# A change to a kernel

A Trainium2 kernel in raw Bass for eight cores. Each change is traced through the code before it is run; then its result is given, and at the end why.

## The inputs

From the reference program:

~~~python
D_MODEL = 1024
BATCH = 1
SEQ = 2048
DEPTH = 1
DN_HEADS = 4
DN_HEAD_DIM = 128
DN_WIDTH = DN_HEADS * DN_HEAD_DIM
CONV_WIDTH = 4
CHUNK = 64
DA_HEADS = 4
DA_QK_DIM = 64
DA_V_DIM = 2 * DA_QK_DIM
DA_WIDTH = DA_HEADS * DA_V_DIM
DA_QK_WIDTH = DA_HEADS * 2 * DA_QK_DIM
LAYER_INDEX = 0
LAMBDA_INIT = 0.8 - 0.6 * math.exp(-0.3 * LAYER_INDEX)
Q_BLOCK = 128
EPS = 1e-6
NEG_INF = -1e30
IN_SPLITS = (3 * DN_WIDTH, DN_WIDTH, DN_HEADS, DN_HEADS,
             DA_QK_WIDTH, DA_QK_WIDTH, DA_WIDTH, DA_WIDTH,
             D_MODEL, D_MODEL)
N_IN = sum(IN_SPLITS)
IN_SPLIT_IDX = [int(i) for i in np.cumsum(IN_SPLITS)[:-1]]
kernel_name = "hybrid_gdn_diffattn_gated_merge"
_drawn_inputs = setup_inputs
def setup_inputs(seed: int = 0) -> dict:
    key = jax.random.key(seed)
    ks = jax.random.split(key, 20)
    nrm = lambda k, shape, s: jax.random.normal(k, shape, jnp.float32) * s
    dt = jnp.exp(jax.random.uniform(ks[5], (DN_HEADS,), jnp.float32,
                                    math.log(1e-3), math.log(1e-1)))
    return {
        "x": nrm(ks[0], (BATCH, SEQ, D_MODEL), 1.0),
        "norm_w": 1.0 + nrm(ks[1], (D_MODEL,), 0.02),
        "w_in": nrm(ks[2], (D_MODEL, N_IN), D_MODEL ** -0.5),
        "conv_w": nrm(ks[3], (CONV_WIDTH, 3 * DN_WIDTH), CONV_WIDTH ** -0.5),
        "a_log": jnp.log(jax.random.uniform(ks[4], (DN_HEADS,), jnp.float32, 1.0, 16.0)),
        "dt_bias": dt + jnp.log(-jnp.expm1(-dt)),
        "dn_norm_w": 1.0 + nrm(ks[6], (DN_HEAD_DIM,), 0.02),
        "q_norm_w": 1.0 + nrm(ks[7], (DA_QK_DIM,), 0.02),
        "k_norm_w": 1.0 + nrm(ks[8], (DA_QK_DIM,), 0.02),
        "lambda_q1": nrm(ks[9], (DA_QK_DIM,), 0.1),
        "lambda_k1": nrm(ks[10], (DA_QK_DIM,), 0.1),
        "lambda_q2": nrm(ks[11], (DA_QK_DIM,), 0.1),
        "lambda_k2": nrm(ks[12], (DA_QK_DIM,), 0.1),
        "da_norm_w": 1.0 + nrm(ks[13], (DA_V_DIM,), 0.02),
        "w_out_a": nrm(ks[14], (DN_WIDTH, D_MODEL), DN_WIDTH ** -0.5),
        "w_out_b": nrm(ks[15], (DA_WIDTH, D_MODEL), DA_WIDTH ** -0.5),
        "w_out": nrm(ks[16], (D_MODEL, D_MODEL), D_MODEL ** -0.5),
    }
def setup_inputs(seed=0):
    import zlib
    import numpy as np
    out = dict(_drawn_inputs(seed))
    spreads = {}
    factors = {'norm_w': 3.575,
     'dn_norm_w': 27.694,
     'q_norm_w': 8.0,
     'k_norm_w': 8.0,
     'lambda_q1': 28.768,
     'lambda_k1': 43.231,
     'lambda_k2': 34.456,
     'da_norm_w': 35.109,
     'lambda_q2': 8.0}
    for name, (base, spread) in spreads.items():
        noise = np.random.default_rng([zlib.crc32(name.encode()), seed]).standard_normal(out[name].shape)
        drawn = base * np.exp(spread * noise) if base else spread * noise
        out[name] = __import__('jax').numpy.asarray(drawn.astype(out[name].dtype))
    for name, factor in factors.items():
        out[name] = (out[name] * factor).astype(out[name].dtype)
    return out
~~~

## The kernel

This version passes the check below. Parts that the changes do not touch are left out, as marked.

~~~python
from contextlib import ExitStack
import numpy as np
import concourse.bass as bass
from concourse import mybir
F32 = mybir.dt.float32
F32R = mybir.dt.float32r
BF16 = mybir.dt.bfloat16
ALU = mybir.AluOpType
ACT = mybir.ActivationFunctionType
AX_X = mybir.AxisListType.X
P = 128
CORES = 8
D_MODEL = 1024
SEQ = 2048
OWN = SEQ // CORES
HEADS = 4
HEAD = 128
QK = 64
WIDTH = HEADS * HEAD
KT = D_MODEL // P
TT = SEQ // P
OT = OWN // P
NB = 512
# ... lines 24 to 27 left out
CHAN_RAW = 3
CHAN_FIRST = (WIDTH, WIDTH + P)
COL_AB = 4 * WIDTH
COL_Q = COL_AB + 2 * HEADS
COL_K = COL_Q + WIDTH
COL_V = COL_K + WIDTH
# ... lines 34 to 39 left out
def split3(nc, out, w_hi, w_lo, x_hi, x_lo, first, last):
    nc.tensor.matmul(out, w_hi, x_hi, start=first, stop=False)
    nc.tensor.matmul(out, w_hi, x_lo, start=False, stop=False)
    return nc.tensor.matmul(out, w_lo, x_hi, start=False, stop=last)
class Constants:
    MADE = ("ident", "tri_incl", "ident_b")
    def __init__(self, nc, k, ins, ctx):
        self.nc, self.k, self.ins = nc, k, ins
        sem = lambda n: ctx.enter_context(nc.semaphore("const_" + n))
        self.s_norm, self.s_cols, self.s_query = sem("norm_loaded"), sem("columns_loaded"), sem("query_column_scaled")
        self.s_fill, self.s_made = sem("filled"), sem("made")
# ... lines 51 to 74 left out
class Stored:
    def __init__(self, nc, ctx):
        sem = lambda n: ctx.enter_context(nc.semaphore("stored_" + n))
        self.norm, self.v, self.convs = ([sem(f"{n}{i}") for i in range(2)] for n in ("keys_queries", "values", "convs"))
        self.rows = [sem(f"rows{i}") for i in range(4)]
        self.norm_end, self.v_end = [(TT + OT) // 2 * 32] * 2, [TT // 2 * 16] * 2
# ... lines 81 to 83 left out
class Decay:
    V = ("bias", "neg", "abs", "max0", "one_plus", "g_pos", "g", "b_plus", "beta")
    A = ("exp_a", "exp_abs", "exp_b", "ln", "eg", "erest", "elast")
    def __init__(self, nc, k, ins, ctx, ps):
        self.nc, self.k, self.ins, self.ps = nc, k, ins, ps
        sem = lambda n: ctx.enter_context(nc.semaphore("dc_" + n))
        sb = lambda n, s: ctx.enter_context(nc.sbuf_tensor("dc_" + n, s, F32))
        self.a_log, self.dt_b = sb("a_log", [P, HEADS]), sb("dt_bias", [P, HEADS])
        self.y, self.ab, self.e, self.eb, self.half = (sb(n, [P, HEADS, TT]) for n in ("y", "abs", "e", "eb", "half"))
        self.ones, self.gt = sb("ones", [P, P]), k.gt
        self.s_ld, self.s_v, self.s_a, self.s_mm, self.s_m = (sem(n) for n in ("loaded", "vector_done", "scalar_done", "summed", "masks"))
# ... lines 95 to 159 left out
def phase_attn_proj(nc, k, ins, h_hi, h_lo, w_in, q_s, k_s, v_s):
# ... lines 161 to 163 left out
    PIECE = 2
    PIECES = KT // PIECE
    RING = 4
    LOGITS = 2 * HEADS
    VW = LOGITS + WIDTH
    VH = VW // 2
    DECAY_TILE = TT + 2
    V_, K_, Q_ = range(3)
# ... lines 172 to 175 left out
    with ExitStack() as ctx:
        const = Constants(nc, k, ins, ctx)
        sem = lambda n: ctx.enter_context(nc.semaphore("ap_" + n))
        sb = lambda n, s, d=F32: ctx.enter_context(nc.sbuf_tensor("ap_" + n, s, d))
        w_raw = k.w_stage[:, 0:KT * VW].rearrange("p (j c n) -> p j c n", j=PIECES, c=PIECE)
        w_hi, w_lo = sb("w_hi", [P, KT, VW], F32R), sb("w_lo", [P, KT, VW], F32R)
# ... lines 182 to 189 left out
        ps = ctx.enter_context(nc.psum_tensor("ap_ps", [P, RING, NB], F32))
# ... lines 191 to 193 left out
        s_whi, s_wlo = sem("w_hi_ready"), sem("w_lo_ready")
# ... lines 195 to 206 left out
        cols = {K_: COL_K, V_: COL_V, Q_: COL_Q}
# ... lines 208 to 216 left out
        def _(sp):
            def load_w(cat):
                for j in range(PIECES):
                    rows = slice(j * PIECE, (j + 1) * PIECE)
                    if cat:
                        sp.wait_ge(s_wlo, (cat - 1) * PIECES + j + 1)
                    at = LOGITS if cat == V_ else 0
# ... lines 224 to 344 left out
        def _(dve):
# ... lines 346 to 363 left out
            def x_lo(t):
                for b in range(TB):
                    dve.wait_ge(s_xhi, t * TB + b + 1)
                    for i in range(CB):
                        c = b * CB + i
                        h = h_hi[:, c, t * P:(t + 1) * P].bitcast(F32)
                        last = nc.vector.scalar_tensor_tensor(h_lo[:, c, t * P:(t + 1) * P], psT[:, b, i * P:(i + 1) * P],
# ... lines 371 to 415 left out
        def _(pe):
# ... lines 417 to 435 left out
            for n, (cat, t) in enumerate(tiles):
                rows = slice(t * P, (t + 1) * P)
# ... lines 438 to 468 left out
def phase_chan_proj(nc, k, h_hi, h_lo, w_in, a_s, qa_s, z_s, g_s):
# ... lines 470 to 472 left out
    RAW, RING, ROWS = CHAN_RAW, 2, 4
    LAG = 2
# ... lines 475 to 484 left out
    turns = []
# ... lines 486 to 499 left out
    for u, turn in enumerate(turns):
        turn.at = u
# ... lines 502 to 507 left out
    with ExitStack() as ctx:
        sem = lambda n: ctx.enter_context(nc.semaphore("cp_" + n))
        sb = lambda n, s, d=F32: ctx.enter_context(nc.sbuf_tensor("cp_" + n, s, d))
# ... lines 511 to 520 left out
        ps = ctx.enter_context(nc.psum_tensor("cp_ps", [P, BANKS * NB], F32))
# ... lines 522 to 524 left out
        s_whi, s_wlo, s_mm = sem("w_hi_ready"), sem("w_lo_ready"), sem("projected")
# ... lines 526 to 533 left out
        def bank(turn, back=0, start=0):
            at = turn.lead - back + start
# ... lines 536 to 541 left out
        def _(sp):
# ... lines 543 to 551 left out
            for u in range(len(turns) + LAG + 1):
# ... lines 553 to 555 left out
                done = turns[u - LAG - 1] if LAG + 1 <= u else None
# ... lines 557 to 739 left out
class Steps:
    def __init__(self, names):
        self.names = names
        self.per_pass = len(names)
    def after(self, passes, name):
        return passes * self.per_pass + self.names.index(name) + 1
def phase_delta(nc, k, ins, a_s, qa_s, z_s, q_s, k_s, v_s):
    Q = NB // P
    PASSES, LAST = TG, TG - 1
    GROUPS = 2
    PER = PASSES // GROUPS
    OWN0 = Q - OT
    STREAMS = range(HEADS)
    PK = HEADS * Q
    GK = PER * PK
    BLK = 32
    HALF = P // 2
    STEPS = BLK - 2
# ... lines 758 to 764 left out
    at = lambda t, i: t // Q % PER * PK + i * Q + t % Q
    own = lambda t: t >= TT - OT
    with ExitStack() as ctx:
        sem = lambda n: ctx.enter_context(nc.semaphore("dl_" + n))
        sb = lambda n, s, d=F32: ctx.enter_context(nc.sbuf_tensor("dl_" + n, s, d))
# ... lines 770 to 772 left out
        K, KT_ = sb("K", [P, PASSES, HEADS, Q, P]), sb("KT", [P, PASSES, HEADS, Q, P])
        V = sb("V", [P, PER, HEADS, Q, P])
        early = k.early_loads
# ... lines 776 to 801 left out
        s_rows, s_in, s_sub, s_fwd, s_out = sem("rows_gathered"), sem("blocks_in"), sem("blocks_started"), sem("substituted"), sem("blocks_out")
# ... lines 803 to 806 left out
        s_ks, s_r, s_pv, s_vn, s_ps, s_S = sem("keys_state"), sem("residual"), sem("new_values"), sem("new_values_copied"), sem("state_product"), sem("state_added")
# ... lines 808 to 811 left out
        rows = lambda ap, n=Q: ap[:, None, :].to_broadcast([P, n, P])
        cols = lambda ap, n=Q: ap[:, :, None].to_broadcast([P, n, P])
# ... lines 814 to 857 left out
        def _(pool):
# ... lines 859 to 862 left out
            def decay_own_keys():
                for i in STREAMS:
                    pool.wait_ge(s_tk, upto(LAST, i))
                    keys = K[:, LAST, i, OWN0:Q]
# ... lines 867 to 967 left out
        def _(dve):
# ... lines 969 to 980 left out
            def blocks_in(g):
                dve.wait_ge(s_rows, (g + 1) * PER * (P // BLK))
                nc.vector.transpose(A[:, :, :], rows_in[:, :, :].rearrange("p k i -> p i k")).then_inc(s_in, 1)
                dve.wait_ge(s_in, g + 1)
                nc.vector.tensor_scalar(T[:, :, :], A[:, :, :], -1.0, None, ALU.mult).then_inc(s_sub, 1)
# ... lines 986 to 988 left out
            def substitute(g, j):
# ... lines 990 to 993 left out
                nc.vector.tensor_tensor(part, A[:, j + 1:BLK, j:j + 1].to_broadcast(shape), T[:, j:j + 1, 0:j].to_broadcast(shape), ALU.mult).then_inc(s_fwd, 1)
                dve.wait_ge(s_fwd, before + 1)
                nc.vector.tensor_tensor(T[:, j + 1:BLK, 0:j], T[:, j + 1:BLK, 0:j], part, ALU.subtract).then_inc(s_fwd, 1)
            def blocks_out(g):
                dve.wait_ge(s_fwd, 2 * (g + 1) * STEPS)
# ... lines 999 to 1010 left out
            def residual(t):
                n, q = t // Q, t % Q
                dve.wait_ge(s_v[n], HEADS * 16)
                for i in STREAMS:
                    dve.wait_ge(s_ks, t * HEADS + i + 1)
                    v = V[:, n % PER, i, q, :]
                    nc.vector.scalar_tensor_tensor(v, bankKS(i), neg_eg[:, i, t:t + 1], v, ALU.mult, ALU.add).then_inc(s_r, 1)
            def state(t):
                for i in STREAMS:
                    dve.wait_ge(s_ps, t * HEADS + i + 1)
                    nc.vector.scalar_tensor_tensor(S[:, i], S[:, i], k.elast[:, i, t:t + 1], bankS(i), ALU.mult, ALU.add).then_inc(s_S, 1)
# ... lines 1022 to 1045 left out
            for t in range(EARLY, TT):
                residual(t)
                state(t)
                if t == LAST * Q + 1:
                    for i in STREAMS:
                        dve.wait_ge(s_aqk, i + 1)
                        nc.vector.tensor_tensor(flat(AT[:, i]), psB[i][:, 0:OWN], flat(DI[:, i]), ALU.mult).then_inc(s_at, 1)
            for i in STREAMS:
# ... lines 1054 to 1056 left out
                nc.vector.tensor_scalar(ss[:, i], ss[:, i], 1.0 / HEAD, EPS, ALU.mult, ALU.add).then_inc(s_ms, 1)
            for i in STREAMS:
                dve.wait_ge(s_rr, i + 1)
                nc.vector.tensor_tensor(on[:, i], oS[:, i], cols(rr[:, i], OT), ALU.mult).then_inc(s_on, 1)
            for i in STREAMS:
                dve.wait_ge(s_to, i + 1)
                dve.wait_ge(s_q, 2 * HEADS * 16)
                nc.vector.scalar_tensor_tensor(flat(oz[:, i]), psA[i][:, 0:OWN], dnw[:, 0:1], flat(Z[:, i]), ALU.mult, ALU.mult).then_inc(s_oz, 1)
            dve.wait_ge(early.s_b, 16)
            nc.vector.tensor_copy(early.bias[:, :], bias_in).then_inc(early.s_bias, 1)
        @block.tensor
        def _(pe):
# ... lines 1069 to 1140 left out
            def state(t):
                n, q = t // Q, t % Q
                g = group(n)
                for i in STREAMS:
                    if t == 0:
                        pe.wait_ge(s_state, 1)
                    else:
                        pe.wait_ge(s_S, t * HEADS - HEADS + i + 1)
                    nc.tensor.matmul(bankKS(i), KT_[:, n, i, q, :], S[:, i], start=True, stop=True).then_inc(s_ks, 1)
                for i in STREAMS:
# ... lines 1151 to 1154 left out
                    nc.tensor.matmul(bankV(i), Y[g][:, at(t, i), :], V[:, n % PER, i, q, :], start=True, stop=True).then_inc(s_pv, 1)
# ... lines 1156 to 1188 left out
            pe.wait_ge(s_S, EARLY * HEADS)
# ... lines 1190 to 1197 left out
class Early:
    HALF_KEYS = SEQ // 2
    def tiles(self, nc, all_phases, ctx):
        sb = lambda n, s, d=F32R: ctx.enter_context(nc.sbuf_tensor("early_" + n, s, d, side="right"))
        with ExitStack() as before:
            dl = lambda n, s: before.enter_context(nc.sbuf_tensor("dl_" + n, s, F32, side="right"))
# ... lines 1204 to 1213 stand in the diff
        self.s_k = [[sem(f"k{h}_half{x}_loaded") for x in range(2)] for h in range(HEADS)]
        self.s_q, self.s_b, self.s_bias, self.s_v = sem("q_loaded"), sem("bias_loaded"), sem("bias_copied"), [sem("v_loaded0"), sem("v_loaded1")]
    def load_keys(self, sp, k_s, h, tile):
        for x in range(2):
            keys = slice(x * self.HALF_KEYS, (x + 1) * self.HALF_KEYS)
            for part in range(2):
                sp.dma_start(tile[part * QK:(part + 1) * QK, :, keys].bitcast(F32),
                             k_s[part, h][:, keys].rearrange("(c r) t -> r c t", c=2)).then_inc(self.s_k[h][x], 16)
    def load_values(self, sp, v_s, h, tile):
        sp.dma_start(tile, v_s[:, h * HEAD:(h + 1) * HEAD].rearrange("(t p) n -> p t n", p=P)).then_inc(self.s_v[h % 2], 16)
    def load_queries(self, sp, q_s):
        for part, tile in ((0, self.q), (1, self.q_low)):
            for half in range(2):
                for c in range(2):
                    sp.dma_start(tile[half * QK:(half + 1) * QK, :, c, :].bitcast(F32),
                                 q_s[part, :, c * QK:(c + 1) * QK, :].rearrange("h r t -> r h t")).then_inc(self.s_q, 16)
# ... lines 1230 to 1243 stand in the diff
        name, row = self.ROWS[j]
        sp.dma_start(self.rows[:, j % self.RAW, :], ins[name][row * P:(row + 1) * P, :]).then_inc(self.s_rows[j % self.RAW], 16)
    def load_gates(self, sp, g_s, n):
        both = g_s.rearrange("(b n) p t -> n p b t", b=2)[n]
        sp.dma_start(self.gates[:, n % self.GATES], both).then_inc(self.s_gates[n % self.GATES], 16)
def phase_attention(nc, k, ins, q_s, k_s, v_s, z_s, g_s):
    GB = OT
    STEPS = HEADS * GB
    LAG = 6
    EBUF = 3
# ... lines 1254 to 1257 left out
    cu = lambda b, c: sum(chunks(x) for x in range(b)) + c
    CU = cu(STEPS, 0)
    CHUNKS = [(b, c) for b in range(STEPS) for c in range(chunks(b))]
    GROUPS = STEPS // GB
    S_RING, A_RING, W_RING, O_RING, G_RING = 2, 2, 4, 1, 2
    turns = []
# ... lines 1264 to 1266 left out
        turns.append(dict(main=t if t < CU else None, tail=t - LAG if t >= LAG else None, step=t // per,
                          begins=t % per == 0, ends=t % per == per - 1, out=None, group={}))
    for y in range(CU, CU + 10):
        turns.append(dict(main=None, tail=y, step=None, begins=False, ends=False, out=None, group={}))
    due = []
    for turn in turns:
# ... lines 1273 to 1282 left out
        if turn["step"] is not None:
# ... lines 1284 to 1287 left out
    tails = {t["tail"]: i for i, t in enumerate(turns) if t["tail"] is not None}
    GROUP_TURN = dict(clamp=0, squares=1, mean=2, normalise=4, transpose=5, gate=6, split=7)
    for b in range(STEPS):
        i = tails[cu(b, chunks(b) - 1) + 2] + 1
        turns[i]["out"] = b
# ... lines 1293 to 1298 stand in the diff
    OVERFLOW = float(np.finfo(np.float32).max) * SHRINK * SHRINK
    CLAMP = 1.92e19
    with ExitStack() as ctx:
# ... lines 1302 to 1308 stand in the diff
        Z = sb("Z", [P, 2, GB, P])
        E = sb("E", [P, EBUF, 2, SEQ])
# ... lines 1311 to 1313 left out
        oacc, sq, oz = sb("oacc", [P, G_RING, GB, HEAD]), sb("sq", [P, GB, HEAD]), sb("oz", [P, GB, P])
        o_hi, o_lo = (lambda g: k.ahead.o[:, g, 0, :]), (lambda g: k.ahead.o[:, g, 1, :])
        ss, r, fits = sb("ss", [P, GB]), sb("r", [P, GB]), sb("fits", [P, GB])
        neg = sb("neg", [P, P], BF16)
        negf = E[:, EBUF - 1, 0, 0:P]
# ... lines 1319 to 1325 stand in the diff
        s_z = [sem("z_loaded0"), sem("z_loaded1")]
        s_q, s_k, s_v, s_bias = early.s_q, early.s_k, early.s_v, early.s_bias
        s_c, s_cst, s_lam, s_lamx = sem("constants_loaded"), sem("mask_made"), sem("lambda_step"), sem("lambda_exp")
        s_S, s_mx, s_ex = sem("scores"), sem("chunk_max"), sem("chunk_exp")
        s_fc, s_f, s_sc, s_cb = sem("factor_step"), sem("factor_exp"), sem("scaled"), sem("combined")
        s_tr, s_ev, s_pv, s_os = sem("weights_transposed"), sem("weights_evacuated"), sem("values_added"), sem("block_out")
# ... lines 1332 to 1337 stand in the diff
            def load_z(h):
                sp.dma_start(Z[:, h % 2].rearrange("p q t -> p (q t)"), z_s[HEADS + h]).then_inc(s_z[h % 2], 16)
            for j, name in enumerate(("lambda_q1", "lambda_k1", "lambda_q2", "lambda_k2")):
                sp.dma_start(lam_in[:, j, :], ins[name].rearrange("(o d) -> o d", o=1).to_broadcast([P, QK])).then_inc(s_c, 16)
            with nc.allow_non_contiguous_dma(reason="one weight per partition, once"):
                sp.dma_start(danw[:, :], ins["da_norm_w"].rearrange("(p o) -> p o", o=1)).then_inc(s_c, 16)
            early.load_values(sp, v_s, 1, V[1])
            load_z(0)
            load_z(1)
            early.load_keys(sp, k_s, 2, keys2)
            for row in range(k.ahead.RAW):
                k.ahead.load_row(sp, ins, row)
            for h in range(HEADS):
                if h + 2 < HEADS:
                    if h == 0:
                        sp.wait_ge(s_S, 2 * cu(GB, 0))
                        early.load_keys(sp, k_s, HEADS - 1, early.keys[0])
                    sp.wait_ge(s_pv, W_RING + cu(GB * (h + 1), 0))
                    early.load_values(sp, v_s, h + 2, V[h % 2])
                if h == 1:
                    for n in range(k.ahead.GATES):
                        k.ahead.load_gates(sp, g_s, n)
# ... lines 1360 to 1365 stand in the diff
            pool.wait_ge(s_cst, 1)
            nc.gpsimd.affine_select(out=negf, in_=negf, compare_op=ALU.is_ge, fill=NEG, base=0,
# ... lines 1368 to 1372 left out
            def scale(y):
                b, c = CHUNKS[y]
                s, cols = b % EBUF, slice(c * NB, c * NB + width(b, c))
                if c == 0:
                    pool.wait_ge(s_fc, FC.after(b, "F0"))
                nc.gpsimd.tensor_tensor(E[:, s, 0, cols], E[:, s, 0, cols], F[:, s, 0, c:c + 1].to_broadcast([P, width(b, c)]),
                                        ALU.mult).then_inc(s_sc, 1)
            def rstd(g):
                pool.wait_ge(s_ms, g + 1)
                nc.gpsimd.tensor_tensor(r[:, :], ss[:, :], k.minus_half[:, 0:GB], ALU.pow).then_inc(s_r, 1)
            def out_lo(g):
                pool.wait_ge(s_ohi, g + 1)
                nc.gpsimd.tensor_tensor(o_lo(g), oz[:, :, :].rearrange("p q t -> p (q t)"), o_hi(g).bitcast(F32),
                                        ALU.subtract).then_inc(s_olo, 1)
# ... lines 1387 to 1394 left out
        def _(act):
            act.sem_inc(s_ex, 2 * S_RING)
# ... lines 1397 to 1405 left out
            def exps(x):
                b, c = CHUNKS[x]
                if c == 0:
                    act.wait_ge(s_tr, 1 + cu(max(b - EBUF + 1, 0), 0))
                act.wait_ge(s_mx, x + 1)
                for comp in range(2):
                    nc.scalar.activation(E[:, b % EBUF, comp, c * NB:c * NB + width(b, c)], psS[:, x % S_RING, comp, 0:width(b, c)],
                                                ACT.Exp, bias=negm[:, b % EBUF, comp, c:c + 1], accum_out=l[:, b % EBUF, comp, c:c + 1]).then_inc(s_ex, 1)
            def evacuate(y):
# ... lines 1415 to 1417 left out
                nc.scalar.activation(aT[:, y % W_RING, 0:n, :], psA[:, y % A_RING, 0:n, :], ACT.Copy).then_inc(s_ev, 1)
            def squares(g):
                act.wait_ge(s_cl, g + 1)
                nc.scalar.activation(sq[:, :, :], sq[:, :, :], ACT.Square, scale=SHRINK).then_inc(s_sq, 1)
# ... lines 1422 to 1427 stand in the diff
                if turn["tail"] is not None and 0 <= turn["tail"] - 1 < CU:
                    evacuate(turn["tail"] - 1)
                if turn["main"] is not None:
                    exps(turn["main"])
                if turn is turns[2]:
# ... lines 1433 to 1438 stand in the diff
        def _(dve):
            def lambda_sums():
                dve.wait_ge(s_c, 5 * 16)
                nc.vector.tensor_tensor(lam_p[:, :, :], lam_in[:, 0::2, :], lam_in[:, 1::2, :], ALU.mult).then_inc(s_lam, 1)
                dve.wait_ge(s_lam, 1)
                nc.vector.tensor_reduce(lam_s[:, :], lam_p[:, :, :], AX_X, ALU.add).then_inc(s_lam, 1)
                nc.vector.tensor_scalar(danw[:, :], danw[:, :], 1.0 - LAMBDA_INIT, None, ALU.mult).then_inc(s_lam, 1)
            def lambda_weight():
                dve.wait_ge(s_lamx, 1)
                nc.vector.tensor_tensor(coef[:, 1:2], lam_s[:, 1:2], lam_s[:, 0:1], ALU.subtract).then_inc(s_lam, 1)
# ... lines 1449 to 1453 left out
            def maxima(x):
                b, c = CHUNKS[x]
                dve.wait_ge(s_S, 2 * (x + 1))
                nc.vector.tensor_reduce(negm[:, b % EBUF, :, c], psS[:, x % S_RING, :, 0:width(b, c)], AX_X,
                                        ALU.max, negate=True).then_inc(s_mx, 1)
            def factor_step(name, b):
                s, n, p = b % EBUF, chunks(b), b
                wide = lambda ap: ap[:, s, :, None].to_broadcast([P, 2, n])
                if name == "M":
                    dve.wait_ge(s_mx, cu(b + 1, 0))
                    nc.vector.tensor_reduce(M[:, s, :], negm[:, s, :, 0:n], AX_X, ALU.min).then_inc(s_fc, 1)
                if name == "fl":
                    dve.wait_ge(s_f, 2 * (p + 1))
                    dve.wait_ge(s_ex, 2 * (S_RING + cu(b + 1, 0)))
                    nc.vector.tensor_tensor(fl[:, s, :, 0:n], f[:, s, :, 0:n], l[:, s, :, 0:n], ALU.mult).then_inc(s_fc, 1)
# ... lines 1469 to 1474 left out
                if name == "F0":
                    dve.wait_ge(s_fc, FC.after(p, "rL"))
                    nc.vector.tensor_scalar(F[:, s, 0, 0:n], f[:, s, 0, 0:n], rL[:, s, 0:1], None, ALU.mult).then_inc(s_fc, 1)
                if name == "F1":
                    nc.vector.tensor_scalar(F[:, s, 1, 0:n], f[:, s, 1, 0:n], rL[:, s, 1:2], coef[:, 1:2], ALU.mult, ALU.mult).then_inc(s_fc, 1)
            def combine(y):
                b, c = CHUNKS[y]
                s, cols = b % EBUF, slice(c * NB, c * NB + width(b, c))
# ... lines 1483 to 1485 left out
                nc.vector.scalar_tensor_tensor(E[:, s, 0, cols], E[:, s, 1, cols], F[:, s, 1, c:c + 1], E[:, s, 0, cols],
                                               ALU.mult, ALU.add).then_inc(s_cb, 1)
            def block_out(b):
# ... lines 1489 to 1491 left out
                dve.wait_ge(s_pv, W_RING + cu(b + 1, 0))
                nc.vector.tensor_copy(oacc[:, g % G_RING, b % GB, :], psO[:, b % O_RING, 0:HEAD]).then_inc(s_os, 1)
            def clamp(g):
                dve.wait_ge(s_os, O_RING + GB * g + GB)
                nc.vector.tensor_scalar(sq[:, :, :], oacc[:, g % G_RING], CLAMP, -CLAMP, ALU.min, ALU.max).then_inc(s_cl, 1)
            def mean(g):
# ... lines 1498 to 1505 left out
                nc.vector.tensor_scalar(ss[:, :], ss[:, :], 1.0 / (HEAD * SHRINK * SHRINK), EPS, ALU.mult, ALU.add).then_inc(s_ms, 1)
            def normalise(g):
                n = g
                dve.wait_ge(s_r, 1 + n + 1)
                nc.vector.tensor_tensor(fits[:, :], fits[:, :], r[:, :], ALU.mult).then_inc(s_rf, 1)
                dve.wait_ge(s_rf, n + 1)
                nc.vector.tensor_tensor(oacc[:, g % G_RING], oacc[:, g % G_RING], fits[:, :, None].to_broadcast([P, GB, HEAD]), ALU.mult).then_inc(s_on, 1)
            def gate(g):
                n = g
                dve.wait_ge(s_ot, G_RING + n + 1)
# ... lines 1516 to 1521 stand in the diff
                if turn["main"] is not None:
                    maxima(turn["main"])
                if turn is turns[2]:
                    lambda_sums()
                if turn is turns[3]:
# ... lines 1527 to 1529 left out
                if turn["tail"] is not None and turn["tail"] < CU:
                    combine(turn["tail"])
                for name, b in turn["factor_after_combine"]:
                    factor_step(name, b)
# ... lines 1534 to 1539 stand in the diff
            pe.wait_ge(s_q, QUERY_DMAS * 16)
            pe.sem_inc(s_tr, 1)
            pe.sem_inc(s_pv, W_RING)
            pe.sem_inc(s_ot, G_RING)
            def scores(x):
                b, c = CHUNKS[x]
                h, w = head(b), width(b, c)
                if b % GB == 0 and c % 2 == 0:
                    pe.wait_ge(s_k[h][c // 2], KEY_DMAS * 16)
                keys = slice(c * NB, c * NB + w)
# ... lines 1550 to 1553 left out
                for comp in range(2):
                    out = psS[:, x % S_RING, comp, 0:w]
                    pe.wait_ge(s_ex, 2 * (x) + comp + 1)
# ... lines 1557 to 1560 left out
                    nc.tensor.matmul(out, q_low[:, h, comp, qcol], kk[h][:, comp, keys], start=False, stop=True).then_inc(s_S, 1)
# ... lines 1562 to 1580 left out
            def out_transpose(g):
                pe.wait_ge(s_on, g + 1)
                pe.wait_ge(s_oz, 1 + g)
# ... lines 1584 to 1589 stand in the diff
                    scores(turn["main"] + 1)
                if turn["tail"] is not None and 0 <= turn["tail"] - 2 < CU:
                    values(turn["tail"] - 2)
                if turn["tail"] is not None and turn["tail"] < CU:
# ... lines 1594 to 1599 stand in the diff
    NT = D_MODEL // P
    TILES = TC // P
    HALVES = D_MODEL // NB
    UNITS = TILES * HALVES
# ... lines 1604 to 1620 stand in the diff
        s_mm, s_add, s_st = sem("out_projected"), sem("residual_added"), sem("stored")
# ... lines 1622 to 1644 stand in the diff
            sp.wait_ge(s_st, TILES * 16)
        @block.gpsimd
        def _(pool):
            def merge(n):
                pool.wait_ge(s_t, n + 1)
# ... lines 1650 to 1693 stand in the diff
                dve.wait_ge(s_mm, u + 1)
# ... lines 1695 to 1727 stand in the diff
    scratch = lambda name, shape: nc.dram_tensor(name, shape, F32, kind="Internal").ap()
    q_s = scratch("q_s", (2, HEADS, P, OWN))
    k_s = scratch("k_s", (2, HEADS, P, SEQ))
    v_s = scratch("v_s", (SEQ, WIDTH))
    a_s = scratch("a_s", (2 * HEADS, SEQ, HEAD))
    qa_s = scratch("qa_s", (HEADS, OWN, HEAD))
    z_s = scratch("z_s", (2 * HEADS, P, OWN))
    g_s = scratch("g_s", (2 * D_MODEL // P, P, OWN))
    with ExitStack() as ctx:
        sb = lambda n, s, d=F32: ctx.enter_context(nc.sbuf_tensor(n, s, d))
# ... lines 1738 to 1748 left out
        k.early_loads = Early()
        k.early_loads.semaphores(nc, ctx)
# ... lines 1751 to 1754 left out
        sb = lambda n, s, d=F32: masks.enter_context(nc.sbuf_tensor(n, s, d))
        k.gt, k.not_up_b = sb("gt", [P, P]), sb("not_up_b", [P, NB // P, P], BF16)
        with ExitStack() as pc:
            sb = lambda n, s, d=F32: pc.enter_context(nc.sbuf_tensor(n, s, d))
            h_hi, h_lo = sb("h_hi", [P, KT, SEQ], F32R), sb("h_lo", [P, KT, SEQ], F32R)
            k.w_stage = sb("w_stage", [P, KT * (WIDTH + 2 * HEADS)])
            k.chan_raw = k.w_stage[:, 0:CHAN_RAW * KT * P].rearrange("p (i c n) -> p i c n", i=CHAN_RAW, c=KT)
            phase_attn_proj(nc, k, ins, h_hi, h_lo, ins["w_in"], q_s, k_s, v_s)
            phase_chan_proj(nc, k, h_hi, h_lo, ins["w_in"], a_s, qa_s, z_s, g_s)
        early_tiles = ExitStack()
# ... lines 1765 to 1771 stand in the diff
_WEIGHTS = ['norm_w', 'w_in', 'conv_w', 'a_log', 'dt_bias', 'dn_norm_w', 'q_norm_w', 'k_norm_w', 'lambda_q1',
            'lambda_k1', 'lambda_q2', 'lambda_k2', 'da_norm_w', 'w_out_a', 'w_out_b', 'w_out']
def kernel(**inputs):
# ... lines 1775 to 1782 left out
    for core in range(CORES):
        ahead = SEQ - OWN * (core + 1)
# ... lines 1785 to 1789 left out
    ins = {name: nc.dram_tensor("in_" + name, a.shape, _mybir.dt.from_np(a.dtype), kind="ExternalInput").ap()
# ... lines 1791 to 1795 left out
~~~

## The check

Each version is built for the chip and then run in the instruction-level simulator with its race detector on. The run must end, and the outputs must be finite and agree with the reference within bounds. A version can fail by a data race, a semaphore race, a deadlock, NaN or inf, wrong values, a read of memory that it has not written, or a refusal by the build. The simulator fills memory that was never written with NaN and refuses most reads of bytes that still belong to an earlier tile. The race detector takes semaphore waits and drains, with what follows from them, as order. Queue order serves between TensorE's matmuls and transposes, except in the row-tile case below; on another engine it does not order a compute instruction's write after an earlier compute instruction's read, whatever the distance. It also counts as data races, when nothing orders them, two engines on one PSUM bank and 32-partition quadrant, reads included; two matmuls from different row tiles of one tiling mode into one bank and quadrant; and two Pool instructions in which different Q7 cores both read or both write the same 16 partitions, the cores being counted from each operand's start partition. A wait on an engine's compute instruction covers its earlier compute instructions. Most reads of SBUF or PSUM bytes last written under another tensor's name are refused, padding included.

## Change 1, to the kernel above

~~~diff
--- before.py
+++ after.py
@@ -1204,10 +1204,11 @@
             gk, blk = 2 * HEADS * TT // 4, 32
             self.dl_levels = dl("Yc", [P, gk, blk]), dl("T5", [P, 2, gk * blk // 2])
             self.dl = dl("Y0", [P, gk, P]), dl("LT1", [P, gk, P]), dl("X", [P, gk, P // 2]),                 *(dl(n, [P, gk, blk]) for n in ("rows", "Xc", "A", "T"))
-        self.o_delta = all_phases.enter_context(nc.sbuf_tensor("early_o_delta", [P, HEADS, 2, OWN], F32R, side="right"))
-        self.keys = [sb("keys0", [P, 2, SEQ]), sb("keys1", [P, 2, SEQ])]
+        lasting = lambda n, s, d=F32R: all_phases.enter_context(nc.sbuf_tensor("early_" + n, s, d, side="right"))
+        self.o_delta = lasting("o_delta", [P, HEADS, 2, OWN])
+        self.keys = [lasting("keys0", [P, 2, SEQ]), lasting("keys1", [P, 2, SEQ])]
+        self.q, self.q_low = lasting("q", [P, HEADS, 2, OWN]), lasting("q_low", [P, HEADS, 2, OWN])
         self.values = sb("values", [P, TT, HEAD], F32)
-        self.q, self.q_low = sb("q", [P, HEADS, 2, OWN]), sb("q_low", [P, HEADS, 2, OWN])
         self.bias = sb("bias", [P, SEQ], BF16)
     def semaphores(self, nc, ctx):
         sem = lambda n: ctx.enter_context(nc.semaphore("early_" + n))
@@ -1230,14 +1231,21 @@
     def load_bias(self, sp, key_bias, bias_in):
         sp.dma_start(bias_in, key_bias.to_broadcast([P, SEQ])).then_inc(self.s_b, 16)
 class Ahead:
-    RAW, GATES = 8, 4
+    RAW, GATES, BRANCH = 8, 4, WIDTH // P
     ROWS = [(name, j) for name, n in (("w_out_a", WIDTH // P), ("w_out_b", WIDTH // P), ("w_out", D_MODEL // P)) for j in range(n)]
-    def __init__(self, nc, ctx):
+    def __init__(self, nc, ctx, early):
         sb = lambda n, s, d=F32: ctx.enter_context(nc.sbuf_tensor("ahead_" + n, s, d))
         sem = lambda n: ctx.enter_context(nc.semaphore("ahead_" + n))
         self.rows = sb("rows", [P, self.RAW, D_MODEL])
         self.o = sb("o", [P, HEADS, 2, OWN], F32R)
         self.gates = sb("gates", [P, self.GATES, 2, OWN])
+        self.keys2 = sb("keys2", [P, 2, SEQ], F32R)
+        rows = lambda tile: tile[:, :, :].rearrange("p a (b d) -> p (a b) d", d=D_MODEL)
+        low = [tile[:, :, :, :].rearrange("p h c t -> p (h c t)").rearrange("p (r d) -> p r d", d=D_MODEL) for tile in (early.q, early.q_low)]
+        self.branch_hi = lambda b, c, cols=slice(0, D_MODEL): rows(early.keys[1 - b])[:, c, cols]
+        self.branch_lo = lambda b, c, cols=slice(0, D_MODEL): low[c // 2][:, c % 2, cols] if b else rows(self.keys2)[:, c, cols]
+        self.psum = ctx.enter_context(nc.psum_tensor("ahead_psum", [P, 4, NB], F32))
+        self.branch_a = lambda n: self.psum[:, n // 2, n % 2 * OWN:(n % 2 + 1) * OWN]
         self.s_rows = [sem(f"row{i}_loaded") for i in range(self.RAW)]
         self.s_gates = [sem(f"gates{i}_loaded") for i in range(self.GATES)]
     def load_row(self, sp, ins, j):
@@ -1293,6 +1301,18 @@
         if b % GB == GB - 1:
             for name, late in GROUP_TURN.items():
                 turns[i + late]["group"][name] = b // GB
+    BRANCH = k.ahead.BRANCH
+    drain = CU
+    for turn in turns:
+        turn["high"], turn["low"], turn["branch"] = [], [], []
+    for j in range(BRANCH):
+        at = [i for i, turn in enumerate(turns) if turn["step"] == STEPS - BRANCH + j and turn["main"] is not None]
+        turns[at[2]]["high"].append(j)
+        turns[drain + 3 + j]["high"].append(BRANCH + j)
+        turns[drain + 1 + j]["low"].append(j)
+        turns[drain + 6 + j // 2]["low"].append(BRANCH + j)
+    for n in range(KT):
+        turns[drain + 5 + n]["branch"].append(n)
     FC = Steps(("M", "fl", "L", "rL", "F0", "F1"))
     KEY_DMAS, QUERY_DMAS = 2, 8
     SHRINK = 2.0 ** -4
@@ -1302,7 +1322,7 @@
         sem = lambda n: ctx.enter_context(nc.semaphore("at_" + n))
         sb = lambda n, s, d=F32: ctx.enter_context(nc.sbuf_tensor("at_" + n, s, d))
         early = k.early_loads
-        keys2 = sb("keys2", [P, 2, SEQ], F32R)
+        keys2 = k.ahead.keys2
         kk = [early.keys[0], early.keys[1], keys2, early.keys[0]]
         V = [early.values[:, :, :], sb("V", [P, TT, HEAD])[:, :, :]]
         q, q_low, bias = early.q, early.q_low, early.bias
@@ -1319,7 +1339,7 @@
         lam_in, lam_p = (E[:, EBUF - 1, 1, a * QK:b * QK].rearrange("p (j d) -> p j d", d=QK) for a, b in ((0, 4), (4, 6)))
         lam_s, coef = sb("lam_s", [P, 2]), sb("coef", [P, 2])
         danw = sb("danw", [P, 1])
-        psS = ctx.enter_context(nc.psum_tensor("at_psS", [P, S_RING, 2, NB], F32))
+        psS = k.ahead.psum[:, :, :].rearrange("p (s c) n -> p s c n", c=2)
         psA = ctx.enter_context(nc.psum_tensor("at_psA", [P, A_RING, 4, P], F32))
         psO = ctx.enter_context(nc.psum_tensor("at_psO", [P, O_RING, NB], F32))
         psT = ctx.enter_context(nc.psum_tensor("at_psT", [P, GB, P], F32))
@@ -1332,6 +1352,7 @@
         s_cl, s_rf = sem("clamped"), sem("rstd_masked")
         s_sq, s_msum, s_ms, s_r, s_on, s_ot, s_oz = sem("squared"), sem("summed"), sem("mean"), sem("rstd"), sem("normed"), sem("out_transposed"), sem("gated")
         s_ohi, s_olo = sem("out_hi"), sem("out_lo")
+        s_whi, s_wlo = sem("branch_weights_hi"), sem("branch_weights_lo")
         block = ctx.enter_context(nc.Block())
         @block.sync
         def _(sp):
@@ -1360,6 +1381,9 @@
                 if 1 <= h < HEADS - 1:
                     sp.wait_ge(s_oz, 1 + h)
                     load_z(h + 1)
+            for j in range(2 * BRANCH):
+                sp.wait_ge(s_wlo, j + 1)
+                k.ahead.load_row(sp, ins, k.ahead.RAW + j)
         @block.gpsimd
         def _(pool):
             nc.gpsimd.memset(negf, 0.0).then_inc(s_cst, 1)
@@ -1422,6 +1446,13 @@
             def out_hi(g):
                 act.wait_ge(s_oz, 1 + g + 1)
                 nc.scalar.activation(o_hi(g), oz[:, :, :].rearrange("p q t -> p (q t)"), ACT.Copy).then_inc(s_ohi, 1)
+            def row_hi(j):
+                if j == 0:
+                    act.wait_ge(s_S, 2 * cu(2 * GB, 0))
+                if j == BRANCH:
+                    act.wait_ge(s_S, 2 * CU)
+                act.wait_ge(k.ahead.s_rows[j], 16)
+                nc.scalar.activation(k.ahead.branch_hi(j // BRANCH, j % BRANCH), k.ahead.rows[:, j, :], ACT.Copy).then_inc(s_whi, 1)
             for turn in turns:
                 if turn["begins"] and 1 <= turn["step"] <= STEPS:
                     factor_exp(turn["step"] - 1)
@@ -1433,6 +1464,8 @@
                     lambda_exp()
                 if "squares" in turn["group"]:
                     squares(turn["group"]["squares"])
+                for j in turn["high"]:
+                    row_hi(j)
                 if "split" in turn["group"]:
                     out_hi(turn["group"]["split"])
         @block.vector
@@ -1516,6 +1549,13 @@
                 dve.wait_ge(s_z[g % 2], (g // 2 + 1) * 16)
                 dve.wait_ge(s_olo, 1 + n)
                 nc.vector.scalar_tensor_tensor(oz[:, :, :], psT[:, :, :], danw[:, 0:1], Z[:, g % 2], ALU.mult, ALU.mult).then_inc(s_oz, 1)
+            def row_lo(j):
+                if j == 0:
+                    dve.wait_ge(s_S, 2 * CU)
+                b, c = j // BRANCH, j % BRANCH
+                dve.wait_ge(s_whi, j + 1)
+                nc.vector.tensor_tensor(k.ahead.branch_lo(b, c), k.ahead.rows[:, j, :], k.ahead.branch_hi(b, c).bitcast(F32),
+                                        ALU.subtract).then_inc(s_wlo, 1)
             for turn in turns:
                 if turn["out"] is not None:
                     block_out(turn["out"])
@@ -1534,6 +1574,8 @@
                 for name, run in (("clamp", clamp), ("mean", mean), ("normalise", normalise), ("gate", gate)):
                     if name in turn["group"]:
                         run(turn["group"][name])
+                for j in turn["low"]:
+                    row_lo(j)
         @block.tensor
         def _(pe):
             pe.wait_ge(s_bias, 1)
@@ -1584,6 +1626,15 @@
                 for j in range(GB):
                     last = nc.tensor.transpose(psT[:, j, :], oacc[:, g % G_RING, j, :], k.ident[:, :])
                 last.then_inc(s_ot, 1)
+            def branch(n):
+                if n == 0:
+                    pe.wait_ge(s_ex, 2 * (S_RING + CU))
+                    pe.wait_ge(s_wlo, BRANCH)
+                o = k.early_loads.o_delta
+                cols = slice(n * P, (n + 1) * P)
+                for c in range(BRANCH):
+                    split3(nc, k.ahead.branch_a(n), k.ahead.branch_hi(0, c, cols), k.ahead.branch_lo(0, c, cols),
+                           o[:, c, 0, :], o[:, c, 1, :], c == 0, c == BRANCH - 1)
             scores(0)
             for turn in turns:
                 if turn["main"] is not None and turn["main"] + 1 < CU:
@@ -1594,6 +1645,8 @@
                     transpose(turn["tail"])
                 if "transpose" in turn["group"]:
                     out_transpose(turn["group"]["transpose"])
+                for n in turn["branch"]:
+                    branch(n)
 def phase_output(nc, k, ins, g_s, out):
     TC = OWN
     KA = WIDTH // P
@@ -1604,17 +1657,19 @@
     RING, RAW = Ahead.GATES, Ahead.RAW
     ROWS = Ahead.ROWS
     PIECES = len(ROWS)
-    on_pool = lambda j: j < RAW and j % 3 == 2
+    FIRST = 2 * KA
+    on_pool = lambda j: j in (FIRST + 2, FIRST + 5)
     with ExitStack() as ctx:
         sem = lambda n: ctx.enter_context(nc.semaphore("out_" + n))
         sb = lambda n, s, d=F32: ctx.enter_context(nc.sbuf_tensor("out_" + n, s, d))
-        w_hi, w_lo = sb("w_hi", [P, PIECES, D_MODEL], F32R), sb("w_lo", [P, PIECES, D_MODEL], F32R)
-        y, y_hi, y_lo = sb("y", [P, 2, TC]), sb("y_hi", [P, NT, TC], F32R), sb("y_lo", [P, NT, TC], F32R)
+        w_hi, w_lo = sb("w_hi", [P, NT, D_MODEL], F32R), sb("w_lo", [P, NT, D_MODEL], F32R)
+        y = sb("y", [P, 2, TC])
+        y_hi, y_lo = (k.ahead.keys2[:, half, :].rearrange("p (n t) -> p n t", t=TC) for half in range(2))
         raw = lambda j: k.ahead.rows[:, j % RAW, :]
         xt = raw
-        o, gates = (k.early_loads.o_delta, k.ahead.o), k.ahead.gates
-        psY = ctx.enter_context(nc.psum_tensor("out_psY", [P, RING, 2, TC], F32))
-        psX = ctx.enter_context(nc.psum_tensor("out_psX", [P, UNITS, NB], F32))
+        o, gates = k.ahead.o, k.ahead.gates
+        psY = ctx.enter_context(nc.psum_tensor("out_psY", [P, RING, NB], F32))
+        psX = k.ahead.psum
         s_x = sem("x_loaded")
         s_whi, s_lo_v, s_lo_p = sem("w_hi_ready"), sem("w_lo_ready_vector"), sem("w_lo_ready_pool")
         s_y, s_t, s_sum, s_yhi, s_ylo = sem("branches_projected"), sem("gated"), sem("merged"), sem("y_hi_ready"), sem("y_lo_ready")
@@ -1622,23 +1677,20 @@
         block = ctx.enter_context(nc.Block())
         x = ins["x"]
         def wait_split(engine, j):
-            engine.wait_ge(s_lo_p if on_pool(j) else s_lo_v, sum(on_pool(i) == on_pool(j) for i in range(j + 1)))
+            engine.wait_ge(s_lo_p if on_pool(j) else s_lo_v, sum(on_pool(i) == on_pool(j) for i in range(FIRST, j + 1)))
         def split_lo(engine, op, j, done):
-            engine.wait_ge(s_whi, j + 1)
-            op.tensor_tensor(w_lo[:, j, :], raw(j), w_hi[:, j, :].bitcast(F32), ALU.subtract).then_inc(done, 1)
+            c = j - FIRST
+            engine.wait_ge(s_whi, c + 1)
+            op.tensor_tensor(w_lo[:, c, :], raw(j), w_hi[:, c, :].bitcast(F32), ALU.subtract).then_inc(done, 1)
         @block.sync
         def _(sp):
-            for j in range(RAW, PIECES):
-                wait_split(sp, j - RAW)
-                k.ahead.load_row(sp, ins, j)
-                if j >= PIECES - (NT - RING):
-                    n = j - PIECES + NT
-                    sp.wait_ge(s_sum, n - RING + 1)
-                    k.ahead.load_gates(sp, g_s, n)
             for i in range(TILES):
-                wait_split(sp, RAW + i)
+                wait_split(sp, FIRST + i)
                 tok = SEQ - OWN + i * P
                 sp.dma_start(xt(i), x[tok:tok + P, :]).then_inc(s_x, 16)
+            for n in range(RING, NT):
+                sp.wait_ge(s_sum, n - RING + 1)
+                k.ahead.load_gates(sp, g_s, n)
             for i in range(TILES):
                 sp.wait_ge(s_add, (i + 1) * HALVES)
                 sp.dma_start(out[i * P:(i + 1) * P, :], xt(i)).then_inc(s_st, 16)
@@ -1650,44 +1702,46 @@
                 if n >= 2:
                     pool.wait_ge(s_ylo, n - 1)
                 nc.gpsimd.tensor_tensor(y[:, n % 2, :], gates[:, n % RING, 0, :], gates[:, n % RING, 1, :], ALU.add).then_inc(s_sum, 1)
-            for j in range(RAW):
-                if on_pool(j):
-                    split_lo(pool, nc.gpsimd, j, s_lo_p)
+            split_lo(pool, nc.gpsimd, FIRST + 2, s_lo_p)
             for n in range(NT):
                 merge(n)
+                if n == 2:
+                    split_lo(pool, nc.gpsimd, FIRST + 5, s_lo_p)
         @block.scalar
         def _(act):
             def row_hi(j):
                 act.wait_ge(k.ahead.s_rows[j % RAW], (j // RAW + 1) * 16)
-                nc.scalar.activation(w_hi[:, j, :], raw(j), ACT.Copy).then_inc(s_whi, 1)
+                nc.scalar.activation(w_hi[:, j - FIRST, :], raw(j), ACT.Copy).then_inc(s_whi, 1)
             def y_high(n):
                 act.wait_ge(s_sum, n + 1)
                 nc.scalar.activation(y_hi[:, n, :], y[:, n % 2, :], ACT.Copy).then_inc(s_yhi, 1)
-            for j in range(RAW):
+            for j in range(FIRST, FIRST + NT // 2):
                 row_hi(j)
             for n in range(NT):
                 y_high(n)
-                row_hi(RAW + n)
+                if n < NT // 2:
+                    row_hi(FIRST + NT // 2 + n)
         @block.vector
         def _(dve):
             def gated(n):
+                dve.wait_ge(k.ahead.s_gates[n % RING], (n // RING + 1) * 16)
+                nc.vector.tensor_tensor(gates[:, n % RING, 0], k.ahead.branch_a(n), gates[:, n % RING, 0], ALU.mult)
                 dve.wait_ge(s_y, n + 1)
-                dve.wait_ge(k.ahead.s_gates[n % RING], (n // RING + 1) * 16)
-                nc.vector.tensor_tensor(gates[:, n % RING], psY[:, n % RING], gates[:, n % RING], ALU.mult).then_inc(s_t, 1)
+                nc.vector.tensor_tensor(gates[:, n % RING, 1], psY[:, n % RING, 0:TC], gates[:, n % RING, 1], ALU.mult).then_inc(s_t, 1)
             def y_low(n):
                 dve.wait_ge(s_yhi, n + 1)
                 dve.wait_ge(s_sum, n + 1)
                 nc.vector.tensor_tensor(y_lo[:, n, :], y[:, n % 2, :], y_hi[:, n, :].bitcast(F32), ALU.subtract).then_inc(s_ylo, 1)
-            for j in range(RAW):
-                if not on_pool(j):
-                    split_lo(dve, nc.vector, j, s_lo_v)
+            mine = [j for j in range(FIRST, PIECES) if not on_pool(j)]
+            for j in mine[:2]:
+                split_lo(dve, nc.vector, j, s_lo_v)
             for n in range(NT):
                 gated(n)
                 if n:
                     y_low(n - 1)
-                    split_lo(dve, nc.vector, RAW + n - 1, s_lo_v)
+                if 2 + n < len(mine):
+                    split_lo(dve, nc.vector, mine[2 + n], s_lo_v)
             y_low(NT - 1)
-            split_lo(dve, nc.vector, PIECES - 1, s_lo_v)
             dve.wait_ge(s_x, TILES * 16)
             for u in range(UNITS):
                 i, cols = u // HALVES, slice(u % HALVES * NB, (u % HALVES + 1) * NB)
@@ -1695,33 +1749,26 @@
                 nc.vector.tensor_tensor(xt(i)[:, cols], psX[:, u, :], xt(i)[:, cols], ALU.add).then_inc(s_add, 1)
         @block.tensor
         def _(pe):
-            def branch(n, b):
+            def branch(n):
                 if n >= RING:
                     pe.wait_ge(s_t, n - RING + 1)
                 cols = slice(n * P, (n + 1) * P)
                 for c in range(KA):
-                    j = b * KA + c
-                    if n == 0:
-                        wait_split(pe, j)
-                    last = split3(nc, psY[:, n % RING, b, :], w_hi[:, j, cols], w_lo[:, j, cols],
-                                  o[b][:, c, 0, :], o[b][:, c, 1, :], c == 0, c == KA - 1)
-                if b:
-                    last.then_inc(s_y, 1)
+                    last = split3(nc, psY[:, n % RING, 0:TC], k.ahead.branch_hi(1, c, cols), k.ahead.branch_lo(1, c, cols),
+                                  o[:, c, 0, :], o[:, c, 1, :], c == 0, c == KA - 1)
+                last.then_inc(s_y, 1)
             def project(u):
                 tok, cols = slice(u // HALVES * P, (u // HALVES + 1) * P), slice(u % HALVES * NB, (u % HALVES + 1) * NB)
+                pe.wait_ge(s_t, 2 * (u + 1))
                 for c in range(NT):
                     if u == 0:
                         pe.wait_ge(s_ylo, c + 1)
-                        wait_split(pe, 2 * KA + c)
+                        wait_split(pe, FIRST + c)
                     last = split3(nc, psX[:, u, :], y_hi[:, c, tok], y_lo[:, c, tok],
-                                  w_hi[:, 2 * KA + c, cols], w_lo[:, 2 * KA + c, cols], c == 0, c == NT - 1)
+                                  w_hi[:, c, cols], w_lo[:, c, cols], c == 0, c == NT - 1)
                 last.then_inc(s_mm, 1)
-            for b in range(2):
-                for n in range(RING):
-                    branch(n, b)
-            for n in range(RING, NT):
-                for b in range(2):
-                    branch(n, b)
+            for n in range(NT):
+                branch(n)
             for u in range(UNITS):
                 project(u)
 def build(nc, ins, out):
@@ -1765,7 +1812,7 @@
         k.early_loads.tiles(nc, ctx, early_tiles)
         phase_delta(nc, k, ins, a_s, qa_s, z_s, q_s, k_s, v_s)
         masks.close()
-        k.ahead = Ahead(nc, ctx)
+        k.ahead = Ahead(nc, ctx, k.early_loads)
         phase_attention(nc, k, ins, q_s, k_s, v_s, z_s, g_s)
         early_tiles.close()
         phase_output(nc, k, ins, g_s, out)
~~~

### Trace

1. The hunks, in order.
 - `Early.tiles`: `keys0`, `keys1`, `q`, `q_low` move to `all_phases`; `values` now follows `q_low`.
 - `Ahead`: gains `keys2`, a four-bank `psum`, and the views `branch_hi`, `branch_lo`, `branch_a`.
 - Attention schedule: lists `high`, `low`, `branch` per turn.
 - Attention tiles: `keys2` and `psS` become `k.ahead` memory; new semaphores `s_whi`, `s_wlo`.
 - sync: loads rows 8 to 15 behind `s_wlo`. Scalar: `row_hi`. Vector: `row_lo`. PE: `branch(n)`.
 - Output: `w_hi`, `w_lo` shrink to 8 rows; `y_hi`, `y_lo` lie in `keys2`; `psX` is `k.ahead.psum`; `psY` is four banks; Pool splits rows 10 and 13; `gated` is two instructions; `project` waits on `s_t`.
 - `build`: `Ahead(nc, ctx, k.early_loads)`.

2. Right-side layout, KiB from the start. The delta tiles are Yc 0-4, T5 4-8, Y0 8-24, LT1 24-40, X 40-48, rows 48-52, Xc 52-56, A 56-60, T 60-64. The early tiles before were o_delta 0-8, keys0 8-24, keys1 24-40, values 40-48, q 48-56, q_low 56-64, bias 64-68. After: q 40-48, q_low 48-56, values 56-64. Does an early load now hit a live delta tile? Queries land on X instead of rows and Xc, and values on A and T. The sync code of `phase_delta` that issues these loads is left out, so this place stays open. If the query loads sit behind the end of the last group's inversion, nothing changes; a wait tied only to rows, Xc, A and T would be too early for X. No printed line shows such a wait.

3. Stack order. `values` and `bias` come after the lasting tiles, and `early_tiles.close()` frees only those two. `Ahead` is made after `masks.close()` on the other side. The nesting closes.

4. Space. Attention swaps owners only. The output phase had 128 + 16 KiB for weights and y splits; it now has 64 KiB, plus 16 (`keys2`) and 48 (keys, q, q_low) retained, which is less. PSUM in attention: 4 (`ahead_psum`) + 2 (psA) + 1 + 1 = 8 banks. Output: 4 + 4 = 8.

5. Views. `rows(tile)` turns [P, 2, 2048] into [P, 4, 1024]. `low` turns [P, 4, 2, 256] into [P, 2, 1024] per tile, with c = 0..3 giving `low[0]` rows 0, 1 and `low[1]` rows 0, 1. Later reads use the same tensor names as the writes, so no foreign-name read arises. `y_hi` is [P, 8, 256] out of 2048 elements.

6. Turn indices. The formulas for `chunks` and `per` are left out; 2048 keys over `NB` suggest four chunks, so `CU` = 32 with 8 steps. `turns` then reaches CU + LAG + 10 = 48 entries. Row_hi 0..3 fall on turns 18, 22, 26, 30; row_hi 4..7 on 35..38; row_lo 0..3 on 33..36; row_lo 4..7 on 38, 38, 39, 39; branch 0..7 on 37..44. All exist.

7. Does `row_hi(0)` overwrite keys1 while head 1 reads it? It waits `s_S >= 2*cu(2*GB, 0)` = 32, and `s_S` rises by one per component, two per chunk. So chunks 0..15, heads 0 and 1, are finished. `kk` uses `early.keys[1]` for head 1 only. The key DMA is ordered too, through the PE wait on `s_k`.

8. Row_hi 4..7 write keys0, which head 3 uses through `kk[3]`. `act.wait_ge(s_S, 2 * CU)` precedes j = 4, so all scores are over. Row_lo 0..3 write keys2 and row_lo 4..7 write q and q_low; `dve.wait_ge(s_S, 2 * CU)` at j = 0 covers both. Row_lo j waits `s_whi >= j + 1`.

9. Raw rows. sync loads row 8 + j into slot j after `s_wlo >= j + 1`. That subtraction is the last read of slot j, and its wait on `s_whi` covers the Scalar read. `s_rows[j]` reaches 32 only after the wait for 16 was passed, so no ambiguous increment exists.

10. PSUM takeover. `branch(0)` waits `s_ex >= 2 * (S_RING + CU)`: the initial 4 plus 64 exponentials equals 68. Each `exps(x)` waited `s_mx >= x + 1`, so the Vector maxima are over too. It also waits `s_wlo >= 4`, covering keys1 and keys2. Groups n = 0 and 1 share bank 0. Group 1's `start` clears written-bits over the bank, but the Trainium skill's PSUM page says only bits are cleared, and group 0 is already complete, so its data stays.

11. Deadlock at the tail? PE turn 37 needs Vector turn 36, which needs Scalar turns up to 30 and the last scores, issued by PE in turn 30. Scalar turns 35..38 need only final scores and loaded rows. Vector turn 38 needs Scalar turn 36, turn 39 needs 38. No backward edge appears in the added waits.

12. Across phases, `gated` reads `branch_a(n)` with no semaphore, since `branch` increments none. The engines pass the end of one `nc.Block()` before the next; the printed lines do not show its drain. Attention also frees and reuses SBUF there with no printed wait, so the question rests on the block boundary. The matmuls precede that boundary in the PE stream.

13. Output splits. `mine` = 8, 9, 11, 12, 14, 15. `wait_split(11)` asks `s_lo_v` 3, `wait_split(15)` 6, `wait_split(10)` `s_lo_p` 1, `wait_split(13)` 2. Each matches execution order.

14. Output cycle check. Scalar does rows 8..11, then y_high(n) with row 12 + n. Vector n = 1: row 12 needs y_high(0), needing merge(0) after gated(0). Vector n = 3: row 15 needs y_high(3), needing merge(3), which needs `s_t` 4, `s_ylo` 2 and Pool's row 13; row 13 needs only y_high(1). Vector has issued y_low(2) and gated(3) by then. It closes.

15. `gated(n)`: each instruction takes one PSUM and one SBUF input, legal by the PSUM page. The unsignalled first half is covered by the `s_t` increment of the second, since a wait on an engine's compute instruction covers its earlier compute instructions. Gate reloads n = 4..7 wait `s_sum >= n - 3`, after both readers. x loads wait `s_lo_v` 1 and 2, freeing slots 0 and 1.

16. `psX` over `branch_a`: project(u) writes bank u, last read by gated(2u + 1), and waits `s_t >= 2 * (u + 1)`; for u = 3 that is 8. Project(0) also waits `s_ylo` to 8. y_hi and y_lo overwrite keys2, whose readers were attention's branch matmuls; output's branch reads keys0, q and q_low. w_hi and y_hi are covered transitively through the lo semaphores.

17. Weighing. The riskiest printed access is PE's reuse of the score banks and then `psX` over the kept branch sums; the `s_ex` wait of `branch(0)` and `pe.wait_ge(s_t, 2 * (u + 1))` close both. The residue is the reshuffled overlay in step 2, where a too-early query load would be a data race. No printed fault was found, so a pass is the forecast.

Verdict before the run: it passes the check (chance of passing: 77 in 100).

### Result

The version passed the check. It also gave the right result on a Trainium2 chip.

## Why change 1 passed

A near version deadlocked:

~~~text
DeadlockException: Deadlock detected!
simulate(): machine quiescent with 55 timeline(s) still parked — deadlock:
  core 0 I-9724: parked on SemWait { wait: SyncWait { sync_type: semaphore, id: 132, ant_name: Some("out_merged"), wait_mode: sem_ge_imm, wait_value: Some(1), wait_reg: None }, receive_overhead_ns: 0 }
  core 0 I-9741: parked on SemWait { wait: SyncWait { sync_type: semaphore, id: 137, ant_name: Some("out_w_hi_ready"), wait_mode: sem_ge_imm, wait_value: Some(6), wait_reg: None }, receive_overhead_ns: 35 }
[cut]
~~~

From that version to this one:

~~~diff
--- before.py
+++ after.py
@@ -1703,9 +1703,9 @@
                     pool.wait_ge(s_ylo, n - 1)
                 nc.gpsimd.tensor_tensor(y[:, n % 2, :], gates[:, n % RING, 0, :], gates[:, n % RING, 1, :], ALU.add).then_inc(s_sum, 1)
-            for j in range(FIRST, PIECES):
-                if on_pool(j):
-                    split_lo(pool, nc.gpsimd, j, s_lo_p)
+            split_lo(pool, nc.gpsimd, FIRST + 2, s_lo_p)
             for n in range(NT):
                 merge(n)
+                if n == 2:
+                    split_lo(pool, nc.gpsimd, FIRST + 5, s_lo_p)
         @block.scalar
         def _(act):
~~~

The easiest place to break was the output phase's loop between Pool and Scalar. Pool's split of row 13 (`FIRST + 5`) waits `engine.wait_ge(s_whi, c + 1)` with c = 5, so for 6. Scalar gives only 4 counts before its loop. It then runs `y_high(0)`, row 12, `y_high(1)`, row 13, and each `y_high(n)` first waits `s_sum >= n + 1`, a count that only Pool's `merge(n)` supplies.

The lines that keep it right are `if n == 2:` and `split_lo(pool, nc.gpsimd, FIRST + 5, s_lo_p)`. By then merges 0 to 2 are issued, and count 6 needs only merges 0 and 1. `merge(2)` itself needs `s_t` 3 and `s_ylo` 1, and none of these needs row 13.

The near version ran both Pool splits before any merge. Its message fits: one instruction is parked on `out_merged` for 1, which both Scalar's `y_high(0)` and sync's first gate reload ask for, and one on `out_w_hi_ready` for 6, which only Pool's row 13 asks for. The message names no engine, so it does not say which of the two waits for `out_merged` is shown; in the code both are stuck while no merge runs. The deciding rule comes from the code: each engine's stream meets its waits in order, and here each wait sat before the increment that the other needed.

The kept branch sums are safe too: `pe.wait_ge(s_t, 2 * (u + 1))` holds each `project(u)` until `gated(2u + 1)` has read its bank.

The trace in hindsight. The forecast was right. Step 14 decided it: it tied row 13 to `y_high(1)` and placed `merge(3)` after Pool's row 13. It did not quote the `n == 2` placement or follow the Vector wait for row 14, which needs `y_high(2)` and so `merge(2)`, ahead of Pool's split.

Step 11 is false where it says "Scalar turns 35..38 need only final scores and loaded rows": by its own count of turns they also run `evacuate` for chunks 28 to 31. It also stops too early with "Scalar turns up to 30": before the last block can be combined, Vector's `fl` waits for all its exponentials, the last in Scalar turn 31, and for `factor_exp` of that block, in Scalar turn 32. No cycle follows, as the run ended.

Step 2 is loose where it says "Queries land on X instead of rows and Xc": by its own offsets only `q` moves onto X, and `q_low` now lies on rows and Xc.

Step 2 rested on the left-out loads of `phase_delta`, step 6 on the left-out chunk formulas and step 12 on the unprinted block boundary. The pass settles all three for the simulator. The chip's right result shows no harm in that run, but proves no order.

To carry over. When weight splits are interleaved with merges on several engines, count for each split how many increments the producing engine can give before its own first wait on the splitting engine, and check that the split stands after the merges that the rest need.
